# A change to a kernel

A Trainium2 kernel in Tile. Each change is traced through the code before it is run; then its result is given, and at the end why.

## The inputs

From the reference program:

~~~python
D_MODEL = 1024
BATCH = 1
SEQ = 512
DEPTH = 1
MEM_LEN = 256
ROPE_THETA = 10000.0
EPS = 1e-6
Q_BLOCK = 128
DSA_HEADS = 8
DSA_HEAD_DIM = 64
IDX_HEADS = 8
IDX_DIM = 64
TOPK_MAX = 256
MLA_HEADS = 8
MLA_NOPE = 64
MLA_ROPE = 32
MLA_QK = MLA_NOPE + MLA_ROPE
MLA_V = 64
MLA_Q_RANK = 256
MLA_KV_RANK = 128
MEM_HEADS = 4
MEM_HEAD_DIM = 64
N_GROUPS = 4
EXPERTS_PER_GROUP = 4
N_EXPERTS = N_GROUPS * EXPERTS_PER_GROUP
TOPK_IN_GROUP = 2
D_EXPERT = 256
DSA_WIDTH = DSA_HEADS * DSA_HEAD_DIM
MLA_WIDTH = MLA_HEADS * MLA_V
IN_SIZES = (DSA_WIDTH, DSA_HEAD_DIM, DSA_HEAD_DIM, IDX_HEADS * IDX_DIM, IDX_DIM, IDX_HEADS,
            MLA_Q_RANK, MLA_KV_RANK, MLA_ROPE, D_MODEL, D_MODEL)
IN_OFFSETS = tuple(int(v) for v in np.cumsum(IN_SIZES)[:-1])
N_IN = int(sum(IN_SIZES))
DEPTH_2 = 2
HEAD_DIM = 64
ROPE_DIM = HEAD_DIM // 4
ROPE_THETA_2 = 500000.0
FOX_HEADS = D_MODEL // (2 * HEAD_DIM)
NSA_HEADS = D_MODEL // (2 * HEAD_DIM)
NSA_KV_GROUPS = 2
CMP_BLOCK = 32
def setup_inputs(seed=0):
    out = dict(first_inputs(seed))
    for name, value in second_inputs(seed + 1).items():
        if name != "x":
            out[name + "_2"] = value
    return out
def setup_inputs(seed=0):
    import zlib
    import numpy as np
    out = dict(_drawn_inputs(seed))
    spreads = {}
    factors = {'dsa_q_norm_g': 8.0,
     'dsa_k_norm_g': 5.503,
     'mla_cq_norm_g': 7.129,
     'mla_ckv_norm_g': 7.236,
     'mla_q_norm_g': 8.0,
     'mla_k_norm_g': 7.876,
     'mem_x_norm_g': 5.473,
     'mem_q_norm_g': 7.843,
     'mem_k_norm_g': 8.0,
     'ev_cmp_pos_k_2': 200.0,
     'ev_cmp_pos_v_2': 78.064,
     'od_lambda_2': 8.0,
     'od_subln_g_2': 200.0,
     'moe_norm_g': 7.529,
     'moe_expert_bias': 8.0,
     'sandwich_g_2': 3.141,
     'mem_norm_g_2': 20.501}
    for name, (base, spread) in spreads.items():
        noise = np.random.default_rng([zlib.crc32(name.encode()), seed]).standard_normal(out[name].shape)
        drawn = base * np.exp(spread * noise) if base else spread * noise
        out[name] = __import__('jax').numpy.asarray(drawn.astype(out[name].dtype))
    for name, factor in factors.items():
        out[name] = (out[name] * factor).astype(out[name].dtype)
    return out
~~~

## The kernel

This version passes the check below. Parts that the changes do not touch are left out, as marked.

~~~python
import math
from contextlib import ExitStack
import numpy as np
import concourse.bass as bass
import concourse.tile as tile
from concourse import mybir
from concourse._compat import with_exitstack
F32 = mybir.dt.float32
F32R = mybir.dt.float32r
I32 = mybir.dt.int32
AF = mybir.ActivationFunctionType
OP = mybir.AluOpType
AX = mybir.AxisListType
PSUM = bass.MemoryType.PSUM
T = 512
D = 1024
EPS = 1e-6
NEG = -1e30
PICKED = -3e38
LAM_INIT = 0.8 - 0.6 * math.exp(-0.3)
FFN_GROUPS = (8, 8, 6)
NEXP = 16
SLOTS = 512
def kt(w):
    return w.reshape(w.shape[0] // 128, 128, w.shape[1]).transpose(1, 0, 2)
def ftile(w, j, n=1):
    p = kt(w)
    return np.concatenate([p[:, :, (j + i) * 128:(j + i + 1) * 128].reshape(128, -1) for i in range(n)], axis=1)
def kcols(w, k, groups):
    r = w[k * 128:(k + 1) * 128]
    return np.concatenate([r[:, a:b] for a, b in groups], axis=1)
IN1 = ((640, 1152), (1152, 1216), (512, 576), (576, 640), (1608, 1640), (1480, 1608), (1216, 1224))
IN2 = ((0, 512), (1224, 1480))
EV1 = ((0, 1024),)
EV2 = ((1024, 1536), (2056, 2312), (1536, 1544), (2824, 2848))
EV3 = ((1544, 2056), (2312, 2824))
def chunk_plan():
    p = []
    def add(key, cols, f):
        if isinstance(key[0], tuple):
            key = key[0] + key[1:]
        p.append((key, cols, f))
    def kouter(key, name, l, groups, ks=8):
        n = sum(b - a for a, b in groups)
        for k in range(ks):
            add((key, k), n, lambda a, k=k: kcols(a[name][l], k, groups))
    def tiles(key, name, l, j0, j1, per=1, off=0, k=8):
        for j in range(j0, j1, per):
            add((key, j), per * k * 128, lambda a, j=j: ftile(a[name][l][:, off:], j, per))
    def rows(key, names, l, n, per, cols):
        for c in range(n):
            def f(a, c=c):
                ws = [a[x][l] for x in names]
                w = np.concatenate(ws, axis=1)
                return kt(w)[:, c * per:(c + 1) * per].reshape(128, -1)
            add((key, c), per * cols, f)
    kouter('in1', 'w_in', 0, IN1)
    kouter('in2', 'w_in', 0, IN2)
    tiles('gd', 'w_in', 0, 0, 8, off=1640)
    tiles('gm', 'w_in', 0, 0, 8, off=2664)
    for k in range(2):
        add(('uq', k), 768, lambda a, k=k: kcols(a['mla_w_uq'][0], k, ((0, 768),)))
    def ukv(a):
        w = a['mla_w_ukv'][0].reshape(128, 8, 2, 64)
        return w.transpose(0, 2, 1, 3).reshape(128, 1024)
    add(('ukv', 0), 1024, ukv)
    def brd(a, j):
        w = a['w_branch_dsa'][0].reshape(2, 4, 64, D).transpose(1, 0, 2, 3).reshape(512, D)
        return ftile(w, j, 2)
    for j in range(0, 8, 2):
        add(('brd', j), 1024, lambda a, j=j: brd(a, j))
    rows('mkv', ('mem_w_kv',), 0, 4, 2, 512)
    tiles('brm', 'w_branch_mla', 0, 0, 8, per=2, k=4)
    tiles('wout', 'w_out', 0, 0, 8)
    rows('mq', ('mem_w_q',), 0, 2, 4, 256)
    tiles('mo', 'mem_w_o', 0, 0, 8, per=4, k=2)
    for e in range(NEXP + 1):
        if e < NEXP:
            for c in range(4):
                def gu(a, e=e, c=c):
                    w = np.concatenate([a['moe_w_gate'][0][e], a['moe_w_up'][0][e]], axis=1)
                    return kt(w)[:, 2 * c:2 * c + 2].reshape(128, 1024)
                add(('eg', e, c), 1024, gu)
        if e > 0:
            for c in range(2):
                add(('ed', e - 1, c), 1024, lambda a, e=e - 1, c=c: a['moe_w_down'][0][e][c * 128:(c + 1) * 128])
    kouter('ev1', 'ev_w_in_2', 0, EV1)
    kouter('ev2', 'ev_w_in_2', 0, EV2)
    kouter('ev3', 'ev_w_in_2', 0, EV3)
    for kvi, n in enumerate(('ev_cmp_w1_k_2', 'ev_cmp_w1_v_2')):
        for c in range(2):
            add(('cw1', kvi, c), 1024, lambda a, n=n, c=c: kt(a[n][0])[:, 8 * c:8 * c + 8].reshape(128, 1024))
    for l in range(2):
        if l == 0:
            tiles('evo', 'ev_w_out_2', 0, 0, 8)
        else:
            for r in range(3):
                kouter('od%d' % (r + 1), 'od_w_in_2', 0, ((1024 * r, 1024 * r + 1024),))
            tiles('odo', 'od_w_out_2', 0, 0, 8)
        rows(('kv2', l), ('ca_wk_2', 'ca_wv_2'), l, 4, 2, 512)
        rows(('cq2', l), ('ca_wq_2',), l, 2, 4, 256)
        tiles(('co2', l), 'ca_wo_2', l, 0, 8, per=4, k=2)
        f0 = 0
        for gi, nf in enumerate(FFN_GROUPS):
            for f in range(f0, f0 + nf):
                add(('fg', l, f), 1024, lambda a, l=l, f=f: ftile(a['ffn_wg_2'][l], f))
                add(('fu', l, f), 1024, lambda a, l=l, f=f: ftile(a['ffn_wu_2'][l], f))
            for j in range(8):
                add(('fd', l, gi, j), nf * 128,
                    lambda a, l=l, j=j, f0=f0, nf=nf: ftile(a['ffn_wd_2'][l][f0 * 128:(f0 + nf) * 128], j))
            f0 += nf
    return p
WHOLE = ('cw1',)
PCOL = {}
CMOE = {}
EVC = {}
BROW = {}
CST = {}
def layout_sizes():
    o = 0
    for n, w in (('g_attn', 8), ('g_memx', 8), ('g_mem', 8), ('g_moe', 8), ('g_cq', 2), ('g_ckv', 1),
                 ('sand', 96), ('g_mem2', 16), ('subln', 1)):
        PCOL[n] = (o, w)
        o += w
    PCOL['_'] = o
    o = 0
    for n, w in (('dsa_q', 64), ('dsa_k', 64), ('mla_q', 96), ('mla_k', 96), ('mem_q', 64), ('mem_k', 64)):
        BROW[n] = (o, w)
        o += w
    BROW['_'] = o
    o = 0
    for n, w in (('ident', 128), ('mask', 512), ('freq', 40)):
        CST[n] = (o, w)
        o += w
    CST['_'] = o
    o = 0
    for n, w in (('before', 128), ('ones', 128), ('iota', 16), ('base', 16), ('bias', 16), ('tok', 4)):
        CMOE[n] = (o, w)
        o += w
    CMOE['_'] = o
    o = 0
    for n, w in (('upto', 128), ('cmask', 128), ('pos', 32), ('w2k', 128), ('w2v', 64), ('fb', 8)):
        EVC[n] = (o, w)
        o += w
    EVC['_'] = o
layout_sizes()
def pack(a):
    a = {k: np.asarray(v) for k, v in a.items()}
    out = {}
    plan = chunk_plan()
    out['wall'] = np.concatenate([np.ascontiguousarray(f(a), dtype=np.float32).reshape(-1) for _, _, f in plan])
    x = a['x'][0]
    out['xT'] = np.ascontiguousarray(kt(x.T))
    out['xtok'] = np.ascontiguousarray(kt(x))
    for n, m in (('mem', a['mem'][0]), ('mem2', a['mem_2'][0])):
        out[n + 'T'] = np.ascontiguousarray(kt(m.T))
        out[n + 'tok'] = np.ascontiguousarray(kt(m))
    out['pos'] = np.ascontiguousarray(np.concatenate(
        [a['positions'][0].reshape(4, 128).T, a['positions_2'][0].reshape(4, 128).T], axis=1))
    def col(v):
        return v.reshape(-1, 128).T
    pc = [col(a['attn_norm_g'][0]), col(a['mem_x_norm_g'][0]), col(a['mem_norm_g'][0]), col(a['moe_norm_g'][0]),
          col(a['mla_cq_norm_g'][0]), col(a['mla_ckv_norm_g'][0]),
          col(a['sandwich_g_2'].reshape(-1)), col(a['mem_norm_g_2'].reshape(-1)), col(a['od_subln_g_2'][0])]
    out['pcol'] = np.ascontiguousarray(np.concatenate(pc, axis=1))
    out['brow'] = np.concatenate([a[n][0].reshape(-1) for n in (
        'dsa_q_norm_g', 'dsa_k_norm_g', 'mla_q_norm_g', 'mla_k_norm_g', 'mem_q_norm_g', 'mem_k_norm_g')])
    f1 = np.power(np.float64(10000.0), -(np.arange(32, dtype=np.float32) / np.float32(32)).astype(np.float64))
    f2 = np.power(np.float64(500000.0), -(np.arange(0, 16, 2, dtype=np.float32) / np.float32(16)).astype(np.float64))
    freq = np.concatenate([f1, f2]).astype(np.float32)
    i = np.arange(128)
    tri = np.where(i[None, :] <= i[:, None], 0.0, NEG).astype(np.float32)
    cst = [np.eye(128, dtype=np.float32), np.zeros((128, 384), np.float32), tri,
           np.broadcast_to(freq[None], (128, 40))]
    def row(v):
        return np.broadcast_to(np.asarray(v, np.float32)[None], (128, len(v)))
    out['cmoe'] = np.ascontiguousarray(np.concatenate([
        (i[:, None] < i[None, :]).astype(np.float32), np.ones((128, 128), np.float32), row(np.arange(16) - 64),
        row(np.arange(16) * SLOTS), row(a['moe_expert_bias'][0]), (i[:, None] + 128 * np.arange(4)).astype(np.float32)],
        axis=1))
    out['gmoe'] = np.ascontiguousarray(a['moe_norm_g'][0])
    out['wr'] = np.ascontiguousarray(kt(np.concatenate([a['moe_w_group'][0], a['moe_w_expert'][0]], axis=1)))
    q = i[:, None, None] + 128 * np.arange(4)[None, :, None]
    c = np.arange(32)[None, None, :]
    cmask = np.where((c < 31) & (16 * c + 31 <= q), 0.0, NEG).astype(np.float32).reshape(128, 128)
    w2k = a['ev_cmp_w2_k_2'][0]
    out['evc'] = np.ascontiguousarray(np.concatenate([
        (i[:, None] <= i[None, :]).astype(np.float32), cmask,
        a['ev_cmp_pos_k_2'][0].reshape(16, 128).T, a['ev_cmp_pos_v_2'][0].reshape(16, 128).T,
        w2k, w2k, a['ev_cmp_w2_v_2'][0], row(a['ev_fox_fbias_2'][0])], axis=1))
    out['lam'] = np.ascontiguousarray(a['od_lambda_2'][0].reshape(-1))
    tab = np.zeros((NEXP * SLOTS, 4), np.int32)
    tab[:, 1] = T + np.arange(NEXP * SLOTS) % 128
    out['table'] = tab.view(np.float32)
    out['cst'] = np.ascontiguousarray(np.concatenate(cst, axis=1).astype(np.float32))
    return out
@with_exitstack
def body(ctx: ExitStack, tc: tile.TileContext, io, dbg=None):
    nc = tc.nc
    V, A, G, PE, SP = nc.vector, nc.scalar, nc.gpsimd, nc.tensor, nc.sync
    big = ctx.enter_context(tc.tile_pool(name="big", bufs=16))
    pt = ctx.enter_context(tc.tile_pool(name="pt", bufs=21))
    wpool = ctx.enter_context(tc.tile_pool(name="wp", bufs=4))
    small = ctx.enter_context(tc.tile_pool(name="small", bufs=1))
    const = ctx.enter_context(tc.tile_pool(name="const", bufs=1))
    dram = ctx.enter_context(tc.tile_pool(name="dram", bufs=1, space=bass.MemoryType.DRAM))
    psum = ctx.enter_context(tc.tile_pool(name="ps", bufs=8, space=PSUM))
    ctx.enter_context(tc.manual_schedule())
    def q4(name, shape=(128, 2048), dt=F32):
        return big.tile(list(shape), dt, name=name, tag="q4")
    def tl(name, shape=(128, 512), dt=F32):
        return pt.tile(list(shape), dt, name=name, tag="t")
    def sm(name, n, dt=F32):
        assert n <= 64
        return small.tile([128, n], dt, name=name, tag="s" if n <= 8 else "m", bufs=32 if n <= 8 else 7)
    def bank(shape=(128, 512), dt=F32):
        return psum.tile(list(shape), dt, name="bank", tag="b")
    def f32(ap):
        return ap.bitcast(F32)
    def drain(gen):
        for _ in gen or ():
            pass
    def dbg_stop(name):
        if dbg is None or dbg.get('stop') != name:
            return False
        for j in range(8):
            SP.dma_start(io['out_0'][:, j], X(j))
        return True
    cst = const.tile([128, CST['_']], F32, name="cst")
    pcol = const.tile([128, PCOL['_']], F32, name="pcol")
    brow = const.tile([128, BROW['_']], F32, name="brow")
    posi = const.tile([128, 8], I32, name="posi")
    ones = const.tile([128, 1], F32, name="ones")
    def cs(n):
        o, w = CST[n]
        return cst[:, o:o + w]
    def pc(n, i=0):
        o, _ = PCOL[n]
        return pcol[:, o + i:o + i + 1]
    def br(n):
        o, w = BROW[n]
        return brow[:, o:o + w]
    ident = cs('ident')
    identr = const.tile([128, 128], F32R, name="identr")
    def mask(qt):
        m = cs('mask')
        return m[:, 384 - 128 * qt:512]
    plan = chunk_plan()
    offs = np.cumsum([0] + [128 * c for _, c, _ in plan])
    AHEAD, SPLIT = 2, 1
    ws = {'dma': 0, 'split': 0, 'pos': 0}
    raws, his, los = {}, {}, {}
    def w_dma(i):
        key, c, _ = plan[i]
        raws[i] = wpool.tile([128, c], F32, name="wraw", tag="raw", bufs=3)
        src = bass.AP(tensor=io['wall'].tensor, offset=io['wall'].offset + int(offs[i]), ap=[[c, 128], [1, c]])
        SP.dma_start(raws[i], src)
    def w_split(i):
        c = plan[i][1]
        his[i] = wpool.tile([128, c], F32R, name="whi", tag="hi", bufs=2)
        A.activation(his[i], raws[i], AF.Copy)
        los[i] = wpool.tile([128, c], F32R, name="wlo", tag="lo", bufs=2)
        V.tensor_sub(los[i], raws.pop(i), f32(his[i]))
    def prefetch(upto):
        while ws['dma'] < min(upto, len(plan)):
            w_dma(ws['dma'])
            ws['dma'] += 1
    def weight(*key):
        i = ws['pos']
        assert plan[i][0] == key, (plan[i][0], key)
        ws['pos'] += 1
        prefetch(i + AHEAD + 1)
        while ws['split'] < min(i + SPLIT + 1, len(plan)):
            if plan[ws['split']][0][0] not in WHOLE:
                w_split(ws['split'])
            ws['split'] += 1
        return his.pop(i), los.pop(i)
    def weight_raw(*key):
        i = ws['pos']
        assert plan[i][0] == key and key[0] in WHOLE, (plan[i][0], key)
        ws['pos'] += 1
        prefetch(i + AHEAD + 1)
        ws['split'] = max(ws['split'], i + 1)
        return raws.pop(i)
    state = {'act': None}
    def lnexp():
        if state['act'] != 'lnexp':
            A.preload_act_table_set('natural_log_exp_and_others')
            state['act'] = 'lnexp'
    def tables(name):
        state['act'] = name
    def rstd(ss, n, dim, eps=EPS):
        lnexp()
        v = sm("rv", n)
        V.tensor_scalar(v, ss, 1.0 / dim, eps, op0=OP.mult, op1=OP.add)
        y = sm("ry", n)
        A.activation(y, v, AF.Ln)
        A.activation(y, y, AF.Exp, scale=-0.5)
        u = sm("ru", n)
        V.tensor_mul(u, y, y)
        V.scalar_tensor_tensor(u, u, -0.5, v, op0=OP.mult, op1=OP.mult)
        r = sm("rr", n)
        V.scalar_tensor_tensor(r, u, 1.5, y, op0=OP.add, op1=OP.mult)
        return r
    def bcast_rows(r, n=4):
        b = bank()
        for i in range(n):
            PE.transpose(b[:, i * 128:(i + 1) * 128], r[:, i:i + 1].to_broadcast([128, 128]), ident)
        R = tl("R")
        A.activation(R[:, :n * 128], b[:, :n * 128], AF.Copy)
        return R
    def mm3(out, sh, sl, mh, ml, start, stop):
        PE.matmul(out, sh, mh, start=start, stop=False)
        PE.matmul(out, sh, ml, start=False, stop=False)
        PE.matmul(out, sl, mh, start=False, stop=stop)
    def split_to(hi, lo, src, scale=None):
        if scale is None:
            A.activation(hi, src, AF.Copy)
            V.tensor_sub(lo, src, f32(hi))
        else:
            A.activation(hi, src, AF.Copy, scale=scale)
            V.scalar_tensor_tensor(lo, src, scale, f32(hi), op0=OP.mult, op1=OP.subtract)
    def proj_tok(keys, groups, HH, HL, evac, ntt=4, nk=8, per=1, ncols=None, hook=None):
        banks = {(tt, g): bank() for tt in range(ntt) for g in range(len(groups))}
        for k in range(nk):
            if k % per == 0:
                wh, wl = weight(*keys[k // per])
            o = (k % per) * (ncols or 0)
            for tt in range(ntt):
                sh, sl = HH(k)[:, tt * 128:(tt + 1) * 128], HL(k)[:, tt * 128:(tt + 1) * 128]
                for g, (c, n) in enumerate(groups):
                    PE.matmul(banks[tt, g][:, :n], sh, wh[:, o + c:o + c + n], start=(k == 0), stop=False)
                    PE.matmul(banks[tt, g][:, :n], sh, wl[:, o + c:o + c + n], start=False, stop=False)
                for g, (c, n) in enumerate(groups):
                    PE.matmul(banks[tt, g][:, :n], sl, wh[:, o + c:o + c + n], start=False, stop=(k == nk - 1))
                if k == nk - 1:
                    if tt == 0:
                        drain(hook)
                    evac(tt, [banks[tt, g][:, :n] for g, (c, n) in enumerate(groups)])
            if hook is not None:
                next(hook, None)
    def proj_feat(out, wh, wl, HH, HL, nk=8, cols=slice(None), w0=0, start=True, stop=True):
        for k in range(nk):
            o = w0 + k * 128
            mm3(out, wh[:, o:o + 128], wl[:, o:o + 128], HH(k)[:, cols], HL(k)[:, cols],
                start and k == 0, stop and k == nk - 1)
    def attention(units, la=3):
        n = len(units)
        for s in range(n + la + 4):
            u = s - la - 3
            if 0 <= u < n:
                for f in units[u].get('after', ()):
                    f()
            u = s - la - 1
            if 0 <= u < n:
                U = units[u]
                w = U['w']
                V.tensor_sub(U['ptl'], U['tb'][:, :w].rearrange("p (a b) -> p a b", b=128), f32(U['pth']))
                U['tb'] = None
            u = s - la
            if 0 <= u < n:
                U = units[u]
                w = U['w']
                tb = bank()
                for j in range(w // 128):
                    PE.transpose(tb[:, j * 128:(j + 1) * 128], U['p'][:, j * 128:(j + 1) * 128], ident)
                U['pth'], U['ptl'] = U['dest']()
                A.activation(U['pth'], tb[:, :w].rearrange("p (a b) -> p a b", b=128), AF.Copy)
                U['tb'] = tb
                U['p'] = None
            u = s - 1
            if 0 <= u < n:
                U = units[u]
                U['norm'](U)
            for i in (range(3) if s == 0 else (s + 2,)):
                if i < n:
                    for f in units[i].get('pre', ()):
                        f()
            if s < n:
                U = units[s]
                w = U['w']
                U['st'] = sm("st", 8)
                for m, key in enumerate(('s', 's2')):
                    if key not in U:
                        continue
                    b = bank()
                    ops = U[key]()
                    for i, (l, r) in enumerate(ops):
                        PE.matmul(b[:, :w], l, r, start=(i == 0), stop=(i == len(ops) - 1))
                    p = U['p2' if m else 'p'] = tl("p")
                    mx, l = U['st'][:, 2 * m:2 * m + 1], U['st'][:, 2 * m + 1:2 * m + 2]
                    V.tensor_tensor_reduce(p[:, :w], b[:, :w], U['mask'](), -U['scale'], 3e38, OP.add, OP.min, mx)
                    A.activation(p[:, :w], p[:, :w], AF.Exp, bias=mx, scale=-1.0, accum_out=l)
            yield
    def pt_tiles(H, shape):
        if 'pt' not in H:
            H['pt'] = [q4("pt", shape, F32R) for _ in range(2)]
        return H['pt']
    def softmax_norm(U):
        st, w = U['st'], U['w']
        V.reciprocal(st[:, 4:5], st[:, 1:2])
        G.tensor_scalar(U['p'][:, :w], U['p'][:, :w], st[:, 4:5], 0.0, op0=OP.mult, op1=OP.add)
    def causal_dest(PTh, PTl, qt):
        a = 128 * qt
        e = a + 384 * qt + 128
        def v(t):
            if qt == 0:
                return t[:, None, a:a + 128]
            return bass.AP(tensor=t.tensor, offset=t.offset + a, ap=[list(t.ap[0]), [384, qt + 1], [1, 128]])
        return v(PTh), v(PTl)
    def pv_causal(b, Vh, Vl, PTh, PTl, first, last):
        for kb in range(4):
            n = 512 - 128 * kb
            mh, ml = PTh[:, 512 * kb:512 * kb + n], PTl[:, 512 * kb:512 * kb + n]
            mm3(b[:, 128 * kb:], Vh(kb), Vl(kb), mh, ml, first and kb == 0, last and kb == 3)
    SP.dma_start(pcol, io['pcol'])
    x0 = [q4("x0", (128, 4, 512)) for _ in range(2)]
    for k in range(8):
        SP.dma_start(x0[k // 4][:, k % 4], io['xT'][:, k])
        if k < 3:
            prefetch(k + 1)
    SP.dma_start(cst, io['cst'])
    A.activation(identr, ident, AF.Copy)
    SP.dma_start(posi, io['pos'])
    xt = [q4("xt", (128, 2, 1024)) for _ in range(2)]
    for i in range(2):
        SP.dma_start(xt[i], io['xtok'][:, 2 * i:2 * i + 2])
    b0 = io['brow']
    SP.dma_start(brow, bass.AP(tensor=b0.tensor, offset=b0.offset, ap=[[0, 128], [1, BROW['_']]]))
    lnexp()
    V.memset(ones, 1.0)
    def new_h():
        HH = [q4("hh", (128, 4, 512), F32R) for _ in range(2)]
        HL = [q4("hl", (128, 4, 512), F32R) for _ in range(2)]
        return (lambda k: HH[k // 4][:, k % 4]), (lambda k: HL[k // 4][:, k % 4])
    HH, HL = new_h()
    w_split(0)
    ws['split'] = 1
    for k in range(8):
        split_to(HH(k), HL(k), x0[k // 4][:, k % 4], pc('g_attn', k))
    def tok_rstd(xt, n, name):
        ssx = sm("ssx", n)
        scr = q4("scr", (128, 1024))
        for tt in range(n):
            A.activation(scr, xt(tt), AF.Square, accum_out=ssx[:, tt:tt + 1])
        return rstd(ssx, n, D)
    def sincos(ang, nfree, phase, out):
        kk = tl("kk", (128, 256))
        w = kk[:, :nfree]
        V.tensor_scalar(w, ang, 1.0 / (2 * math.pi), phase / (2 * math.pi), op0=OP.mult, op1=OP.add)
        V.tensor_scalar(w, w, 12582912.0, None, op0=OP.add)
        V.tensor_scalar(w, w, -12582912.0, None, op0=OP.add)
        c1 = 6.28125
        c2 = float(np.float32(np.floor((2 * math.pi - c1) * 2 ** 22) / 2 ** 22))
        c3 = 2 * math.pi - c1 - c2
        V.scalar_tensor_tensor(out, w, -c1, ang, op0=OP.mult, op1=OP.add)
        V.scalar_tensor_tensor(out, w, -c2, out, op0=OP.mult, op1=OP.add)
        V.scalar_tensor_tensor(out, w, -c3, out, op0=OP.mult, op1=OP.add)
        lim = 3.1415925
        if phase:
            V.tensor_scalar(out, out, phase, lim, op0=OP.add, op1=OP.min)
        else:
# ... lines 463 to 465 left out
    def swap_halves(dst, src, S, half, nh):
        V.tensor_mul(dst[..., :half], src[..., half:2 * half], S[..., :half])
        V.tensor_mul(dst[..., half:2 * half], src[..., :half], S[..., half:])
    cos2 = const.tile([128, 4, 16], F32, name="cos2")
    sin2 = const.tile([128, 4, 16], F32, name="sin2")
    tabs = {}
    r1 = {}
    def prelude():
# ... lines 474 to 500 left out
        for n in ('dsa_q', 'dsa_k'):
            g = br(n)
            CS = tl("CS" + n, (128, 4, 128))
            C, S = CS[:, :, :64], CS[:, :, 64:]
# ... lines 505 to 508 left out
        for n in ('mla_q', 'mla_k'):
            g = br(n)
            CS = tl("CS" + n, (128, 4, 128))
            C, S = CS[:, :, :96], CS[:, :, 96:]
# ... lines 513 to 524 left out
    IK, DK, DV, KPE, CKV, IW = (slice(a, b) for a, b in
                                ((0, 64), (64, 128), (128, 192), (192, 224), (224, 352), (352, 360)))
    def ev1(tt, bs):
        r = r1['r'][:, tt:tt + 1]
        A.activation(qi[:, tt], bs[0], AF.Copy, scale=r)
        V.tensor_scalar(g2[:, tt], bs[1], r, None, op0=OP.mult)
# ... lines 531 to 538 left out
    def rope64(t, tt, C, S, nh, bc):
        a = tl("ra", (128, nh, 64))
        Cb = C[:, tt, None, :].to_broadcast([128, nh, 64]) if bc else C
        Sb = S[:, tt, None, :].to_broadcast([128, nh, 64]) if bc else S
        G.tensor_mul(a, t, Cb)
        b = tl("rb", (128, nh, 64))
        swap_halves(b, t, Sb, 32, nh)
        V.tensor_add(t, a, b)
    def ev2(tt, bs):
        A.activation(qa[:, tt], bs[0], AF.Copy, scale=r1[:, tt:tt + 1])
        V.tensor_scalar(cq[tt], bs[1], r1[:, tt:tt + 1], None, op0=OP.mult)
    def key_stack(src, K, nt=4):
        kd = tl("kd", (128, nt, 128))
        G.tensor_scalar(kd[:, :, :64], src, 1.0, 0.0, op0=OP.mult, op1=OP.add)
        G.tensor_scalar(kd[:, :, 64:], src, 1.0, 0.0, op0=OP.mult, op1=OP.add)
        b = bank()
        for tt in range(nt):
            PE.transpose(b[:, tt * 128:(tt + 1) * 128], kd[:, tt], ident)
        split_to(K[0], K[1], b[:, :nt * 128])
    def query_stack(Q, src, n):
        qs = tl("qs", (128, n, 128), F32R)
        A.activation(qs[:, :, :64], src, AF.Copy)
        V.tensor_sub(qs[:, :, 64:], src, f32(qs[:, :, :64]))
        b = bank()
        for i in range(n):
            PE.transpose(b.bitcast(F32R)[:, i * 128:(i + 1) * 128], qs[:, i], identr)
        A.activation(Q, b[:, :n * 128], AF.Copy)
    KI = [tl("ki1", dt=F32R), tl("ki2", dt=F32R)]
    KA = [tl("ka1", dt=F32R), tl("ka2", dt=F32R)]
# ... lines 568 to 599 left out
    VA = [va[:, 0], va[:, 1]]
# ... lines 601 to 620 left out
    def latents():
        CQ = q4("cqT", (128, 4, 512), F32R)
        CK = [tl("ckT", dt=F32R) for _ in range(2)]
# ... lines 624 to 633 left out
    def index_scores():
        groups = [(t, hg) for t in (1, 2, 3) for hg in range(2)]
        Qs = {}
        def prep(i):
            t, hg = groups[i]
            Qs[i] = tl("qit", (128, 4, 128), F32R)
            query_stack(Qs[i].rearrange("p a b -> p (a b)"),
                        qi[:, t, hg * 256:(hg + 1) * 256].rearrange("p (h d) -> p h d", d=64), 4)
        prep(0)
        for i, (t, hg) in enumerate(groups):
# ... lines 644 to 648 left out
            Q = Qs.pop(i)
# ... lines 650 to 663 left out
    def topk_rounds(qt):
        w = 128 * (qt + 1)
        s_ = sc[qt]
        for i in range(16):
            m8 = sm("m8", 8)
            V.max(m8, s_[:, :w])
            V.match_replace(s_[:, :w], m8, s_[:, :w], PICKED)
            if i == 15:
                V.tensor_scalar(s_[:, :w], s_[:, :w], -2e38, NEG, op0=OP.is_gt, op1=OP.mult)
            yield
# ... lines 674 to 692 left out
    OA = [q4("oa", (128, 4, 512), F32R) for _ in range(2)]
    def dsa_units():
        us = []
        for qt in range(4):
            ob = {}
            for hg in range(2):
                Q = {}
                def prep(qt=qt, hg=hg, Q=Q):
                    Q['t'] = tl("qt", (128, 4, 128), F32R)
                    query_stack(Q['t'].rearrange("p a b -> p (a b)"),
                                qa[:, qt, hg * 256:(hg + 1) * 256].rearrange("p (h d) -> p h d", d=64), 4)
                def pv(qt=qt, hg=hg, Q=Q, ob=ob):
                    if hg == 0:
                        ob['b'] = bank()
                    b = ob['b']
                    sl = slice(0, 128) if hg == 0 else slice(64, 192)
                    for kb in range(qt + 1):
                        mm3(b, VA[0][:, kb, sl], VA[1][:, kb, sl], Q['pt'][0][:, kb], Q['pt'][1][:, kb],
                            hg == 0 and kb == 0, hg == 1 and kb == qt)
                    if hg == 1:
                        bv = b.rearrange("p (h q) -> p h q", q=128)
                        o = [OA[i][:, :, qt * 128:(qt + 1) * 128] for i in range(2)]
                        split_to(o[0], o[1], bv)
# ... lines 716 to 727 left out
    def chain(*gens):
        for g in gens:
            yield from g
# ... lines 731 to 746 left out
    CQ, CK = latents()
    mq = [q4("mq", (128, 4, 4, 96)) for _ in range(2)]
    mk = [q4("mk", (128, 4, 4, 96)) for _ in range(2)]
    VM = [q4("vm", (128, 4, 512), F32R) for _ in range(2)]
    def evk(tt, bs):
        for a in range(2):
            A.activation(mk[a][:, tt, :, :64], bs[0][:, a * 256:(a + 1) * 256].rearrange("p (h d) -> p h d", d=64),
                         AF.Copy)
            G.tensor_copy(mk[a][:, tt, :, 64:], kpe[:, tt, None, :].to_broadcast([128, 4, 32]))
        split_to(VM[0][:, tt], VM[1][:, tt], bs[1])
    def evq(tt, bs):
        A.activation(mq[0][:, tt].rearrange("p h d -> p (h d)"), bs[0], AF.Copy)
        V.tensor_copy(mq[1][:, tt].rearrange("p h d -> p (h d)"), bs[1])
# ... lines 760 to 762 left out
    def mla_norm(a):
# ... lines 764 to 774 left out
        for tt in range(4):
            for i, (t, n) in enumerate(((mq[a], 'mla_q'), (mk[a], 'mla_k'))):
                C, S = tabs[n]
# ... lines 778 to 784 left out
    def branch_dsa():
        for j in range(8):
            if j % 2 == 0:
                wh, wl = weight('brd', j)
            b = bank()
            proj_feat(b, wh, wl, lambda k: OA[0][:, k], lambda k: OA[1][:, k], nk=4, w0=(j % 2) * 512)
            g = gates['gd', j]
            V.scalar_tensor_tensor(g, g, 1.0, b, op0=OP.add, op1=OP.mult)
            yield
# ... lines 794 to 798 left out
    OB = [q4("ob", (128, 4, 512), F32R) for _ in range(2)]
    def head_units(nh, prep, s_ops, pv, scale, norm=softmax_norm):
        us = []
        for h in range(nh):
            H = {}
            def pre(h=h, H=H):
                prep(h, H)
# ... lines 806 to 816 left out
    def mla_prep(h, H):
        for n, src in (('q', mq), ('k', mk)):
            b = bank()
            for tt in range(4):
                PE.transpose(b[:96, tt * 128:(tt + 1) * 128], src[h // 4][:, tt, h % 4], ident)
            H[n] = [tl("m" + n, dt=F32R) for _ in range(2)]
            split_to(H[n][0][:96], H[n][1][:96], b[:96])
    def mla_s(h, H, qt, w):
        q = [t[:96, qt * 128:(qt + 1) * 128] for t in H['q']]
        k = [t[:96, :w] for t in H['k']]
        return [(q[0], k[0]), (q[0], k[1]), (q[1], k[0])]
    def mla_pv(h, H):
        b = bank()
        c = (h // 2) * 128
        pv_causal(b, lambda kb: VM[0][:, kb, c:c + 128], lambda kb: VM[1][:, kb, c:c + 128],
                  H['pt'][0], H['pt'][1], True, True)
        p = slice((h % 2) * 64, (h % 2) * 64 + 64)
        split_to(OB[0][p, h // 2], OB[1][p, h // 2], b[p])
# ... lines 835 to 858 left out
        def ev(tt, bs):
            A.activation(kk[:, tt], bs[0][:, :256], AF.Copy, scale=r[:, tt:tt + 1])
            v = bs[0][:, 256:].rearrange("p (a b d) -> p a b d", a=2, b=2)
            d = [vp[:, i, tt].rearrange("p a (c d) -> p a c d", d=64)[:, :, 0:3:2] for i in range(2)]
            for a in range(2):
                split_to(d[0][:, a], d[1][:, a], v[:, a], r[:, tt:tt + 1])
# ... lines 865 to 874 left out
    def head_norm(t, n, g):
        ss = sm("hn", 4 * n)
        for tt in range(n):
            s_ = tl("sqh", (128, 4, 64))
            A.activation(s_, t[:, tt].rearrange("p (h d) -> p h d", d=64), AF.Square)
            V.tensor_reduce(ss[:, 4 * tt:4 * tt + 4], s_, axis=AX.X, op=OP.add)
        r = rstd(ss, 4 * n, 64)
        for tt in range(n):
            x = t[:, tt].rearrange("p (h d) -> p h d", d=64)
            V.tensor_mul(x, x, r[:, 4 * tt:4 * tt + 4, None].to_broadcast([128, 4, 64]))
            G.tensor_mul(x, x, br(g)[:, None, :].to_broadcast([128, 4, 64]))
    mkv = mem_kv('mem', [('mkv', c) for c in range(4)], lambda k: pc('g_mem', k), 'mem_k')
    drain(mkv)
    MH, ML = new_h()
# ... lines 889 to 901 left out
    def X(j):
        return xs[j // 4][:, j % 4]
    class Stat:
        def __init__(self):
            self.acc = None
        def add(self, src):
            if self.acc is None:
                self.acc = tl("acc")
                A.activation(self.acc, src, AF.Square)
            else:
                s_ = tl("sqs")
                A.activation(s_, src, AF.Square)
                G.tensor_add(self.acc, self.acc, s_)
        def rstd(self):
            b = bank()
            for tt in range(4):
                PE.matmul(b[:, tt:tt + 1], self.acc[:, tt * 128:(tt + 1) * 128], ones, start=True, stop=True)
            s_ = sm("ssb", 4)
            V.tensor_copy(s_, b[:, :4])
            return rstd(s_, 4, D)
# ... lines 922 to 937 left out
    H = new_h()
# ... lines 939 to 941 left out
    def cross_attention(name, qkeys, okey, H, st, qnorm, gain, Hn, each=None, finish=None):
        qc = q4("qc", (128, 4, 256))
        rr = {}
        def ev(tt, bs):
            if tt == 0:
                rr['r'] = st.rstd()
            A.activation(qc[:, tt], bs[0], AF.Copy, scale=rr['r'][:, tt:tt + 1])
# ... lines 949 to 952 left out
        OC = q4("oc", (128, 2, 2, 512), F32R)
        us = []
        ob = {}
        for h in range(4):
            S = {}
            def pre(h=h, S=S):
                S['q'] = tl("qt", (128, 4, 128), F32R)
                query_stack(S['q'].rearrange("p a b -> p (a b)"), qc[:, :, h * 64:(h + 1) * 64], 4)
            def pv(h=h, S=S):
                i, odd = h // 2, h % 2
                if not odd:
                    ob['b'] = bank()
                b = ob['b']
                sl = slice(64, 192) if odd else slice(0, 128)
                for kb in range(2):
                    mm3(b, vp[:, 0, kb, i, sl], vp[:, 1, kb, i, sl], S['pt'][0][:, kb], S['pt'][1][:, kb],
                        odd == 0 and kb == 0, odd == 1 and kb == 1)
                if odd:
                    split_to(OC[:, 0, i], OC[:, 1, i], b)
# ... lines 972 to 982 left out
        OH, OL = (lambda k: OC[:, 0, k]), (lambda k: OC[:, 1, k])
# ... lines 984 to 990 left out
    def mc(n):
        o, w = CMOE[n]
        return cm[:, o:o + w]
# ... lines 994 to 996 left out
    hx = dram.tile([T, D], F32, name="hx")
    yx = dram.tile([T + 128, D], F32, name="yx")
    table = dram.tile([NEXP * SLOTS, 4], F32, name="table")
# ... lines 1000 to 1024 left out
    L = tl("L", (128, 4, 20))
# ... lines 1026 to 1028 left out
    def b3(ap, n):
        return ap[:, :, None].to_broadcast([128, ap.shape[1], n])
    def rowc(n, k=4):
        return mc(n)[:, None, :].to_broadcast([128, k, mc(n).shape[1]])
    def red(out, src, op):
        V.tensor_reduce(out, src, axis=AX.X, op=op)
    def first_of(eq, out, low, width):
        t = tl("fo", (128, 4, width))
        V.tensor_mul(t, eq, mc('iota')[:, None, :width].to_broadcast([128, 4, width]))
        red(low, t, OP.min)
        V.tensor_tensor(out, mc('iota')[:, None, :width].to_broadcast([128, 4, width]), b3(low, width),
                        op=OP.is_equal)
    def tile3(name, w):
        return tl(name, (128, 4, w))
# ... lines 1043 to 1069 left out
    for c in range(2):
        red(mx, s16, OP.max)
        o1 = tile3("o1", 16)
        V.tensor_tensor(o1, s16, b3(mx, 16), op=OP.is_equal)
        lo = sm("lo", 4)
        first_of(o1, o1, lo, 16)
        if c == 0:
            V.scalar_tensor_tensor(s16, o1, NEG, s16, op0=OP.mult, op1=OP.add)
# ... lines 1078 to 1083 left out
    M = tl("M", (128, 4, 16), F32R)
# ... lines 1085 to 1088 left out
    before, allones = tri[:, 0], tri[:, 1]
# ... lines 1090 to 1101 left out
    slot = sm("slot", 8)
# ... lines 1103 to 1130 left out
    def load_slots(j):
        s_ = tl("slots", (128, NEXP, 4))
        SP.dma_start(s_, table.rearrange("(e j p) w -> j p e w", j=SLOTS // 128, p=128)[j])
        return s_
    def expert_parts(sl, wfun):
        S = {}
        def gather(e):
            S[e] = {}
            g = S[e]['g'] = q4("gath", (128, D))
            G.indirect_dma_start(out=g, out_offset=None, in_=hx,
                                 in_offset=bass.IndirectOffsetOnAxis(ap=sl[:, e, 0:1].bitcast(I32), axis=0))
        def turn(e):
            h = S[e]['h'] = q4("ht", (128, 2, 8, 128), F32R)
            g = S[e].pop('g')
            for i in range(2):
                b = bank()
                for k in range(4):
                    PE.transpose(b[:, k * 128:(k + 1) * 128], g[:, (4 * i + k) * 128:(4 * i + k + 1) * 128], ident)
                split_to(h[:, 0, 4 * i:4 * i + 4], h[:, 1, 4 * i:4 * i + 4], b.rearrange("p (k t) -> p k t", t=128))
# ... lines 1150 to 1199 left out
    def weight_again(*key):
        i = where[key]
        c = plan[i][1]
        raw = q4("wraw", (128, c))
        SP.dma_start(raw, bass.AP(tensor=io['wall'].tensor, offset=io['wall'].offset + int(offs[i]),
                                  ap=[[c, 128], [1, c]]))
        hi, lo = q4("whi", (128, c), F32R), q4("wlo", (128, c), F32R)
        split_to(hi, lo, raw)
        return hi, lo
    n_most = nc.values_load(mosti[0:1, 0:1], min_val=0, max_val=2 * T)
    with tc.If(n_most > 128):
# ... lines 1211 to 1216 left out
    H = new_h()
# ... lines 1218 to 1227 left out
    def sand(l, i, j):
        return pc('sand', (6 * l + i) * 8 + j)
    def rope16(x, tt, nh):
        v = x[:, :, :16]
        C = cos2[:, tt, None, :].to_broadcast([128, nh, 16])
        S = sin2[:, tt, None, :].to_broadcast([128, nh, 16])
        b = tl("rb2", (128, nh, 16))
        swap_halves(b, v, S, 8, nh)
        G.tensor_mul(v, v, C)
        V.tensor_add(v, v, b)
    def heads(t):
        return t.rearrange("p (h d) -> p h d", d=64)
    def guarded_norm(U):
        st, w = U['st'], U['w']
        G.tensor_scalar(st[:, 1:2], st[:, 1:2], 1e-30, 0.0, op0=OP.max, op1=OP.add)
        V.reciprocal(st[:, 4:5], st[:, 1:2])
        G.tensor_scalar(U['p'][:, :w], U['p'][:, :w], st[:, 4:5], U.get('gate', 0.0), op0=OP.mult,
                        op1=OP.mult if 'gate' in U else OP.add)
    def out_to_y(key, OH, OL, nk, per):
        y = [q4("y", (128, 4, 512)) for _ in range(2)]
        st = Stat()
        for j in range(8):
            if j % per == 0:
                wh, wl = weight(*key, j)
            b = bank()
            proj_feat(b, wh, wl, OH, OL, nk=nk, w0=(j % per) * nk * 128)
            A.activation(y[j // 4][:, j % 4], b, AF.Copy)
            st.add(b)
        return y, st
    def sandwich(y, st, l, i, nxt):
        R = bcast_rows(st.rstd())
        st2 = Stat()
        H = new_h() if nxt is not None else None
# ... lines 1261 to 1270 left out
    xspill = dram.tile([128, 8, 512], F32, name="xspill")
    def spill():
        for i in range(2):
            SP.dma_start(xspill[:, 4 * i:4 * i + 4], xs[i])
    def unspill():
        for i in range(2):
            xs[i] = q4("x", (128, 4, 512))
            SP.dma_start(xs[i], xspill[:, 4 * i:4 * i + 4])
    def even_attention(H, st):
        rr = {}
        def rcol(tt):
            return rr['r'][:, tt:tt + 1]
        fq = q4("fq", (128, 4, 512))
        fk = q4("fk", (128, 4, 512))
        def e1(tt, bs):
            if tt == 0:
                A.activation(fq[:, tt], bs[0], AF.Copy)
                V.tensor_copy(fk[:, tt], bs[1])
                rr['r'] = st.rstd()
                G.tensor_scalar(fq[:, tt], fq[:, tt], rcol(tt), 0.0, op0=OP.mult, op1=OP.add)
                V.tensor_scalar(fk[:, tt], fk[:, tt], rcol(tt), None, op0=OP.mult)
                return
            A.activation(fq[:, tt], bs[0], AF.Copy, scale=rcol(tt))
            V.tensor_scalar(fk[:, tt], bs[1], rcol(tt), None, op0=OP.mult)
# ... lines 1295 to 1297 left out
        def ec(n):
            o, w = EVC[n]
            return c2[:, o:o + w]
        cmpx = [tl("cmpx", (128, 4, 128)) for _ in range(2)]
        fg = tl("fg", (128, 4, 32))
        FV = [q4("fv", (128, 4, 512), F32R) for _ in range(2)]
        def e2(tt, bs):
            split_to(FV[0][:, tt], FV[1][:, tt], bs[0], rcol(tt))
            for a in range(2):
                V.tensor_scalar(cmpx[a][:, tt], bs[1][:, a * 128:(a + 1) * 128], rcol(tt), None, op0=OP.mult)
            V.tensor_scalar(fg[:, tt], bs[1][:, 256:], rcol(tt), None, op0=OP.mult)
        proj_tok([('ev2', k) for k in range(8)], ((0, 512), (512, 288)), H[0], H[1], e2)
        dqk = q4("dqk", (128, 2, 2, 512), F32R)
        DQ, DK = dqk[:, 0], dqk[:, 1]
# ... lines 1312 to 1350 left out
        def e3(tt, bs):
            A.activation(nq[:, tt], bs[0], AF.Copy, scale=rcol(tt))
            V.tensor_scalar(kvt[:, tt].rearrange("p a c -> p (a c)"), bs[1], rcol(tt), None, op0=OP.mult)
        gates = tl("gates", (128, 4, 24))
        def between():
            for tt in range(4):
                rope16(heads(cmpx[0][:, tt]), tt, 2)
            A.activation(gates, fg[:, :, 8:], AF.Exp, scale=-1.0)
            V.tensor_scalar(gates, gates, 1.0, None, op0=OP.add)
            V.reciprocal(gates, gates)
            yield
        proj_tok([('ev3', k) for k in range(8)], ((0, 512), (512, 512)), H[0], H[1], e3, hook=between())
        drain(decay())
        OF = [q4("of", (128, 4, 512), F32R) for _ in range(2)]
        ON = {}
        def fox_prep(h, S):
            S['q'] = tl("qt", (128, 4, 128), F32R)
            query_stack(S['q'].rearrange("p a b -> p (a b)"), fq[:, :, h * 64:(h + 1) * 64], 4)
            S['k'] = [tl("k1", dt=F32R), tl("k2", dt=F32R)]
            key_stack(fk[:, :, h * 64:(h + 1) * 64], S['k'])
        def fox_s(h, S, qt, w):
            p = slice(32 * (h % 4), 32 * (h % 4) + 4)
            return [(S['q'][:, qt], S['k'][0][:, :w]), (S['q'][:, qt], S['k'][1][:, :w]),
                    (DQ[p, h // 4, qt * 128:(qt + 1) * 128], DK[p, h // 4, :w])]
        ob = {}
        def fox_pv(h, S):
            b = bank()
            c = (h // 2) * 128
            pv_causal(b, lambda kb: FV[0][:, kb, c:c + 128], lambda kb: FV[1][:, kb, c:c + 128],
                      S['pt'][0], S['pt'][1], True, True)
            p = slice((h % 2) * 64, (h % 2) * 64 + 64)
            split_to(OF[0][p, h // 2], OF[1][p, h // 2], b[p])
        KS, NV = {}, {}
        def nsa_keys():
            for tt in range(4):
                rope16(heads(nq[:, tt]), tt, 8)
                yield
                for a in (0, 2):
                    rope16(heads(kvt[:, tt, a]), tt, 2)
                yield
            for n, a in (('s', 0), ('w', 2)):
                KS[n] = q4("ks" + n, (128, 2, 2, 512), F32R)
                for g in range(2):
                    key_stack(kvt[:, :, a, g * 64:(g + 1) * 64], (KS[n][:, g, 0], KS[n][:, g, 1]))
                    yield
        def nsa_values():
            for n, a in (('s', 1), ('w', 3)):
                nv = q4("nv", (128, 2, 4, 2, 2, 64), F32R)
                NV[n] = [nv[:, i].rearrange("p k g c d -> p k g (c d)") for i in range(2)]
                s = kvt[:, :, a].rearrange("p t (g d) -> p t g d", d=64)
                for c in range(2):
                    A.activation(nv[:, 0, :, :, c], s, AF.Copy)
                    V.tensor_sub(nv[:, 1, :, :, c], s, f32(nv[:, 0, :, :, c]))
                    yield
        CM = {}
# ... lines 1406 to 1455 left out
        def nsa_units():
            us = []
            for h in range(8):
                g = h // 4
                S = {}
                def pre(h=h, g=g, S=S):
                    S['q'] = tl("qt", (128, 4, 128), F32R)
                    query_stack(S['q'].rearrange("p a b -> p (a b)"), nq[:, :, h * 64:(h + 1) * 64], 4)
# ... lines 1464 to 1477 left out
                def cmp_norm(h=h, S=S):
                    z, m = S['z'], S['m']
                    V.tensor_reduce(m[:, 4:8], z, axis=AX.X, op=OP.add)
                    V.tensor_scalar(m[:, 4:8], m[:, 4:8], 1e-30, None, op0=OP.max)
                    V.reciprocal(m[:, 4:8], m[:, 4:8])
                    V.tensor_mul(m[:, 4:8], m[:, 4:8], gates[:, :, 3 * h])
                    G.tensor_mul(z, z, b3(m[:, 4:8], 32))
                def cmp_turn(S=S):
                    b = bank()
                    for qt in range(4):
                        PE.transpose(b[:32, qt * 128:(qt + 1) * 128], S['z'][:, qt], ident)
                    S['c'] = [tl("pc", dt=F32R) for _ in range(2)]
                    split_to(S['c'][0][:32], S['c'][1][:32], b[:32])
                def pv(n, h=h, g=g, S=S):
                    if n == 's':
                        S['b'] = bank()
                    b = S['b']
                    pt_ = S[n]['pt']
                    pv_causal(b, lambda kb: NV[n][0][:, kb, g], lambda kb: NV[n][1][:, kb, g], pt_[0], pt_[1],
                              n == 's', False)
                    if n == 'w':
                        c = S['c']
                        mm3(b, CM['v'][0][:32, g], CM['v'][1][:32, g], c[0][:32], c[1][:32], False, True)
                        p = slice((h % 2) * 64, (h % 2) * 64 + 64)
                        split_to(ON['h'][p, h // 2], ON['l'][p, h // 2], b[p])
# ... lines 1503 to 1534 left out
    def odd_attention(H, st):
        rr = {}
        def rcol(tt):
            return rr['r'][:, tt:tt + 1]
        QD = [q4("qd", (128, 4, 512)) for _ in range(2)]
# ... lines 1540 to 1553 left out
        KD = [q4("kd", (128, 4, 512)) for _ in range(2)]
        def ropes(ts):
            for tt in range(4):
                for t in ts:
                    rope16(heads(t[:, tt]), tt, 8)
                yield
        def o2(tt, bs):
            for a in range(2):
                if a:
                    V.tensor_scalar(KD[a][:, tt], bs[a], rcol(tt), None, op0=OP.mult)
                else:
                    A.activation(KD[a][:, tt], bs[a], AF.Copy, scale=rcol(tt))
        proj_tok([('od2', k) for k in range(8)], ((0, 512), (512, 512)), H[0], H[1], o2, hook=ropes(QD))
        VD = [[q4("vd", (128, 4, 512), F32R) for _ in range(2)] for _ in range(2)]
        def o3(tt, bs):
            for a in range(2):
                split_to(VD[0][a][:, tt], VD[1][a][:, tt], bs[a], rcol(tt))
        lam = sm("lam", 4)
        def lambdas():
            lp = tl("lp", (128, 4, 64))
            a = io['lam']
            SP.dma_start(lp, bass.AP(tensor=a.tensor, offset=a.offset, ap=[[0, 128], [64, 4], [1, 64]]))
            t = tl("lpm", (128, 2, 64))
            V.tensor_mul(t, lp[:, 0:4:2], lp[:, 1:4:2])
            V.tensor_reduce(lam[:, :2], t, axis=AX.X, op=OP.add)
            lnexp()
            A.activation(lam[:, :2], lam[:, :2], AF.Exp)
            V.tensor_sub(lam[:, 2:3], lam[:, 1:2], lam[:, 0:1])
            V.tensor_scalar(lam[:, 3:4], lam[:, 2:3], -LAM_INIT, None, op0=OP.add)
            yield
        proj_tok([('od3', k) for k in range(8)], ((0, 512), (512, 512)), H[0], H[1], o3,
                 hook=chain(ropes(KD), lambdas()))
        OD = {}
        fin = {}
        def finish_half(a):
            ss, O = fin.pop(a)
            s_ = sm("sd", 16)
            V.tensor_copy(s_, ss[:, :16])
            r = rstd(s_, 16, 128)
            OD[a] = [q4("od", (128, 4, 512), F32R) for _ in range(2)]
            gcol = sm("gcol", 1)
            V.tensor_scalar(gcol, pc('subln'), 1.0 - LAM_INIT, None, op0=OP.mult)
            for h in range(4):
                R = bcast_rows(r[:, 4 * h:4 * h + 4])
                V.tensor_mul(O[:, h], O[:, h], R)
                split_to(OD[a][0][:, h], OD[a][1][:, h], O[:, h], gcol)
        def diff_norm(U):
            st, w = U['st'], U['w']
            G.tensor_scalar(st[:, 1:4:2], st[:, 1:4:2], 1e-30, 0.0, op0=OP.max, op1=OP.add)
            V.reciprocal(st[:, 4:6], st[:, 1:4:2])
            V.tensor_mul(st[:, 5:6], st[:, 5:6], lam[:, 3:4])
            G.tensor_scalar(U['p'][:, :w], U['p'][:, :w], st[:, 4:5], 0.0, op0=OP.mult, op1=OP.add)
            V.scalar_tensor_tensor(U['p'][:, :w], U['p2'][:, :w], st[:, 5:6], U['p'][:, :w], op0=OP.mult, op1=OP.add)
            U['p2'] = None
        def d_prep(h, S):
            a, c = h // 4, (h % 4) * 128
            S['q'], S['k'] = [], []
            for m in range(2):
                s = slice(c + 64 * m, c + 64 * m + 64)
                q = tl("qt", (128, 4, 128), F32R)
                query_stack(q.rearrange("p a b -> p (a b)"), QD[a][:, :, s], 4)
                k = [tl("k1", dt=F32R), tl("k2", dt=F32R)]
                key_stack(KD[a][:, :, s], k)
                S['q'].append(q)
                S['k'].append(k)
        def d_s(h, S, qt, w, m=0):
            return [(S['q'][m][:, qt], S['k'][m][i][:, :w]) for i in range(2)]
        def d_pv(h, S):
            a, c = h // 4, (h % 4) * 128
            b = bank()
            pv_causal(b, lambda kb: VD[0][a][:, kb, c:c + 128], lambda kb: VD[1][a][:, kb, c:c + 128],
                      S['pt'][0], S['pt'][1], True, True)
            if a not in fin:
                fin[a] = (bank(), q4("o", (128, 4, 512)))
# ... lines 1628 to 1641 left out
    def ffn(l, H, st):
        R = bcast_rows(st.rstd())
# ... lines 1644 to 1682 left out
    for l in range(2):
        spill()
        if l == 0:
            OH, OL = even_attention(H, st)
            y, st = out_to_y(('evo',), OH, OL, 8, 1)
        else:
            OH, OL = odd_attention(H, st)
# ... lines 1690 to 1704 left out
def build(arrays, outs, dbg=None):
    import concourse.bacc as bacc
    nc = bacc.Bacc("TRN2", target_bir_lowering=False, num_devices=1)
    io = {}
    for n, a in arrays.items():
        io[n] = nc.dram_tensor("in_" + n, a.shape, mybir.dt.from_np(a.dtype), kind="ExternalInput").ap()
    for n, s in outs.items():
        io[n] = nc.dram_tensor(n, s, F32, kind="ExternalOutput").ap()
    with tile.TileContext(nc) as tc:
        body(tc, io, dbg)
    return nc
def kernel(**inputs):
    from concourse.bass_utils import run_bass_kernel_spmd
    arrays = pack(inputs)
    nc = build(arrays, {'out_0': (128, 8, 512)})
    r = run_bass_kernel_spmd(nc, [{"in_" + n: a for n, a in arrays.items()}], core_ids=[0])
    o = np.asarray(r.results[0]['out_0'])
    return np.ascontiguousarray(o.transpose(2, 1, 0).reshape(1, T, D))
~~~

## The check

Each version is built for the chip and then run in the instruction-level simulator with its race detector on. The run must end, and the outputs must be finite and agree with the reference within bounds. A version can fail by a data race, a semaphore race, a deadlock, NaN or inf, wrong values, a read of memory that it has not written, or a refusal by the build. The simulator fills memory that was never written with NaN and refuses most reads of bytes that still belong to an earlier tile. Tile gives a tile its slot at its first write; tiles of one tag take their slots in the order in which the code first writes them, while other ready work may be reordered; a deadlock over slots is found when the kernel is built.

## Change 1, to the kernel above

~~~diff
--- before.py
+++ after.py
@@ -199,7 +199,7 @@
     nc = tc.nc
     V, A, G, PE, SP = nc.vector, nc.scalar, nc.gpsimd, nc.tensor, nc.sync
     big = ctx.enter_context(tc.tile_pool(name="big", bufs=16))
-    pt = ctx.enter_context(tc.tile_pool(name="pt", bufs=21))
+    pt = ctx.enter_context(tc.tile_pool(name="pt", bufs=20))
     wpool = ctx.enter_context(tc.tile_pool(name="wp", bufs=4))
     small = ctx.enter_context(tc.tile_pool(name="small", bufs=1))
     const = ctx.enter_context(tc.tile_pool(name="const", bufs=1))
@@ -252,7 +252,7 @@
     raws, his, los = {}, {}, {}
     def w_dma(i):
         key, c, _ = plan[i]
-        raws[i] = wpool.tile([128, c], F32, name="wraw", tag="raw", bufs=3)
+        raws[i] = wpool.tile([128, c], F32, name="wraw", tag="raw", bufs=2)
         src = bass.AP(tensor=io['wall'].tensor, offset=io['wall'].offset + int(offs[i]), ap=[[c, 128], [1, c]])
         SP.dma_start(raws[i], src)
     def w_split(i):
~~~

### Trace

1. Hunk one lowers pool `pt` from `bufs=21` to `bufs=20`. All `tl(...)` tiles use its one tag "t", so that tag loses a slot of 128 x 512 fp32, 2 KiB per partition. Hunk two lowers tag "raw" in `wpool` from 3 to 2 slots; a slot is at most 1024 or 1152 fp32 columns, about 4 KiB. No shape, index, bank or semaphore is edited.

2. Space: both hunks only free SBUF, so no allocation can newly fail to fit.

3. Raw slots, first trips. The prologue calls `prefetch(k + 1)` for k = 0, 1, 2, so `w_dma(0)`, `w_dma(1)`, `w_dma(2)` are written before `w_split(0)`. With two slots, chunk 2's first write waits for the release of raw 0. Its last reader is `V.tensor_sub(los[0], raws.pop(0), f32(his[0]))` in `w_split(0)`, which comes later in the code.

4. Does that wait close a cycle? The DMA of chunk 2 sits on the SP queue. Behind it in SP order come `x0[..][:, 3..7]`, `cst`, `posi`, `xt`, `brow`. The split of chunk 0 needs raw 0 (DMA already issued ahead), a "hi" slot and a "lo" slot, both free. But on the A queue, before `w_split(0)`, stands `A.activation(identr, ident, AF.Copy)`, which reads `cst`. `SP.dma_start(cst, io['cst'])` is after chunk 2's DMA on SP.

5. The order in numbers. SP: pcol, x0 k=0, raw0, x0 k=1, raw1, x0 k=2, raw2, x0 k=3..7, cst. ACT: identr copy (needs cst), table preload, then his[0] copy. DVE: memset, then los[0] subtraction (needs his[0]). So raw2 waits for los[0], los[0] for his[0], his[0] stands behind identr, identr waits for cst, and cst stands behind raw2 on SP. If every queue keeps the code's order, this is a closed cycle.

6. Is the code's order kept? The kernel enters `ctx.enter_context(tc.manual_schedule())`, whose name says the written order is the schedule. The slots of one tag are in any case taken in the order of writing. If other ready work could be reordered, `cst` might go ahead of raw2 and the cycle would dissolve; with a manual schedule nothing printed does that.

7. Could the release of raw 0 be handled at the point where raw 2 is allocated? When the writing instruction for raw 2 is reached in program order, both slots hold tiles whose last readers are not yet issued. At that point of the code no slot is free to give: the release of raw 0 depends on an instruction later in that same order. With in-order engines, the SP wait is at least the cycle of step 5. A deadlock over slots is found at build.

8. Steady state of raw, for completeness. `weight` at position i runs `prefetch(i + 3)`, so DMAs are issued up to chunk i+2 and only afterwards splits up to i+1. At i = 0: raw2 was already issued; chunk 1 is split. At i = 1: `w_dma(3)` is issued while raw 2 is still unsplit and raw 1 is gone, so two are live: 2 and 3. At a middle i: raw i+1 and i+2 are live, which fits two. The prologue is the place where three are live: 0, 1, 2.

9. `cw1` chunks. `weight_raw` pops raw i and returns it unsplit, after prefetching i+2. The returned raw i plus i+1 and i+2 would be three. Chunk i+2 then waits for the consumer of raw i, written later in the code. That consumer is in compress, left out. SP holding one DMA may or may not feed that consumer, so this place is not decided here.

10. Tag "t" at 20. Peak users: attention units hold "qt", "k1", "k2", "p" tiles and, in the odd layer, two of each per head plus two `p` per unit with la = 3. Other live ones include KI, KA, tabs and kpe. Much of this lies in left-out lines (prelude, latents, head_units, gate_tiles), so the peak cannot be counted. Whether 21 was tight stays open.

11. Race or stale data? Could a smaller pool let raw 2 overwrite raw 0 early? Tile gives a slot only after its accessors finish, so the result is waiting, not corruption. Values are unchanged wherever the program proceeds.

12. Forecast: the first fault met is the prologue's third raw DMA, which needs a slot freed only by `w_split(0)`, behind the identr copy that needs `cst`, itself queued behind that DMA on SP. It precedes any shortage in "t". The expected failure is a deadlock over slots reported when the kernel is built.

Verdict before the run: it deadlocks (chance of passing: 6 in 100).

### Result

The version deadlocked.

~~~text
DeadlockException: Deadlock detected!
Tile wraw_93 (needed by I-94, InstDMACopy from kernel.py::257) is waiting for a slot of tag 'raw' of pool 'wp' (bufs=2); all of that tag's slots are held by wraw_87, wraw_90.
If the tiles on a line above must be live at the same time, raise bufs= for their tag or give some of them another tag.
  line 1719, in kernel: nc = build(arrays, {'out_0': (128, 8, 512)})
  line 1713, in build: with tile.TileContext(nc) as tc:
~~~

## Trying a fix

Steps 3 to 5 found it: I-94 is chunk 2's DMA, `wraw_87` and `wraw_90` are raws 0 and 1, and bufs=2 set it off. Chunk 2 must follow `w_split(0)`. `weight` after `cw1`, and `weight_raw`, likewise have three raws live, so their DMAs move later too.

~~~diff
--- before.py
+++ after.py
@@ -270,9 +270,10 @@
         assert plan[i][0] == key, (plan[i][0], key)
         ws['pos'] += 1
-        prefetch(i + AHEAD + 1)
         while ws['split'] < min(i + SPLIT + 1, len(plan)):
+            prefetch(ws['split'] + 1)
             if plan[ws['split']][0][0] not in WHOLE:
                 w_split(ws['split'])
             ws['split'] += 1
+        prefetch(i + AHEAD + 1)
         return his.pop(i), los.pop(i)
     def weight_raw(*key):
@@ -280,5 +281,5 @@
         assert plan[i][0] == key and key[0] in WHOLE, (plan[i][0], key)
         ws['pos'] += 1
-        prefetch(i + AHEAD + 1)
+        prefetch(i + AHEAD)
         ws['split'] = max(ws['split'], i + 1)
         return raws.pop(i)
@@ -418,5 +419,5 @@
     for k in range(8):
         SP.dma_start(x0[k // 4][:, k % 4], io['xT'][:, k])
-        if k < 3:
+        if k < 2:
             prefetch(k + 1)
     SP.dma_start(cst, io['cst'])
~~~

The prologue now fills only raws 0 and 1, and `weight` writes the splits before the DMA of i+2. In `weight_raw` the DMA of i+1 waits for raw i-1, the same release that i+2 needed with three slots. No extra slot is taken and both reduced counts stay. The main risk is tag "t" at 20 slots, whose peak lies partly in left-out lines and may show a shortage that the first fault hid. Chance of passing: 56 in 100.

The patched version passed the check.

The run passes with both reduced counts kept, 20 on "t" and 2 on `raw`; the patched version was not run on a chip. The patch cures the fault. It gives up lead: the DMA of chunk i+2 is written after the split of i+1, and `weight_raw` prefetches one chunk ahead, not two. No run tested the prologue's edit without those to `weight` and `weight_raw`, so the run does not show that either of these is needed. No other printed place needs mending.

## Why change 1 failed

The rule that decides the case comes from the code and the message: a tile waits when all slots of its tag are held, and this deadlocks when the release that it waits for stands behind its own first write in the order that is kept.

The original prologue wrote `AHEAD + 1` = 3 raw tiles ahead of `w_split(0)`, and `bufs=3` on `raw` covered exactly that. The message names the slots, not the queue cycle through `cst` and `identr`.

On a chip. The build stops while the instructions are being ordered, so no program exists and nothing reaches a chip.

The trace in hindsight. The forecast was right. Steps 3 to 5 decided it: three raw tiles are written ahead of `w_split(0)`, and that split stands behind the third one's DMA through `identr` and `cst`.

Step 1 is false in "at most 1024 or 1152 fp32 columns": the widest plan entry is 1024 columns, 4096 bytes per partition; `IN1` sums to 872.

Step 8 is false in "The prologue is the place where three are live": step 9 finds three at `cw1`, and the first `weight` after it, at position i, prefetches i+2 while i and i+1 are unsplit, also three.

Step 6 leaned on the name `manual_schedule`. Steps 9 and 10 rested on left-out lines. The patched version settles step 10's doubt for this check: 20 slots of "t" are enough beside two raw slots. Whether the places after the prologue would have deadlocked in their original order was not run.

To carry over. When a prefetch tag's `bufs` is cut, count the tiles still held together with those that the prologue and each `prefetch` call write before the first instruction that releases one, and compare that with the new count. Where that is more than there are slots, see whether that release stands behind the write that waits.
